# A change to a kernel

A Trainium2 kernel in Tile for eight cores. Each change is traced through the code before it is run; then its result is given, and at the end why.

## The inputs

From the reference program:

~~~python
D_MODEL = 1024
BATCH = 1
SEQ = 2048
DEPTH = 1
N_MEM = 256
HEAD_DIM = 64
SB_HEADS = 6
DSA_HEADS = 6
MEM_HEADS = 4
SB_W = SB_HEADS * HEAD_DIM
DSA_W = DSA_HEADS * HEAD_DIM
MEM_W = MEM_HEADS * HEAD_DIM
MIX_W = SB_W + DSA_W + MEM_W
KV_RANK = 128
IDX_HEADS = 8
IDX_DIM = 32
TOPK_MAX = 256
N_BUCKETS = 32
MAX_DISTANCE = 128
BLOCK_Q = 128
RMS_EPS = 1e-6
IN_SPLITS = (SB_W, SB_W, SB_W, SB_W,
             DSA_W, KV_RANK, DSA_W, IDX_HEADS * IDX_DIM, IDX_DIM, IDX_HEADS,
             MEM_W, MEM_W)
IN_COLS = sum(IN_SPLITS)
kernel_name = "hymba_sb_dsa_mem_hybrid"
_drawn_inputs = setup_float32
def setup_float32(seed: int = 0) -> dict:
    key = jax.random.key(0)
    ks = jax.random.split(key, 12)
    f32 = jnp.float32
    x = jax.random.normal(ks[0], (BATCH, SEQ, D_MODEL), f32)
    mem = jax.random.normal(ks[1], (BATCH, N_MEM, D_MODEL), f32)
    pre_norm_g = 1.0 + 0.05 * jax.random.normal(ks[2], (DEPTH, D_MODEL), f32)
    post_norm_g = 1.0 + 0.05 * jax.random.normal(ks[3], (DEPTH, D_MODEL), f32)
    w_in = jax.random.normal(ks[4], (DEPTH, D_MODEL, IN_COLS), f32) * D_MODEL ** -0.5
    w_uk = jax.random.normal(ks[5], (DEPTH, KV_RANK, DSA_HEADS, HEAD_DIM), f32) * KV_RANK ** -0.5
    w_uv = jax.random.normal(ks[6], (DEPTH, KV_RANK, DSA_HEADS, HEAD_DIM), f32) * KV_RANK ** -0.5
    kv_norm_g = 1.0 + 0.05 * jax.random.normal(ks[7], (DEPTH, KV_RANK), f32)
    w_mem_kv = jax.random.normal(ks[8], (DEPTH, D_MODEL, 2 * MEM_W), f32) * D_MODEL ** -0.5
    w_out = jax.random.normal(ks[9], (DEPTH, MIX_W, D_MODEL), f32) * MIX_W ** -0.5
    rel_bias = 0.5 * jax.random.normal(ks[10], (N_BUCKETS, DSA_HEADS), f32)
    return {"x": x, "mem": mem, "pre_norm_g": pre_norm_g, "post_norm_g": post_norm_g,
            "w_in": w_in, "w_uk": w_uk, "w_uv": w_uv, "kv_norm_g": kv_norm_g,
            "w_mem_kv": w_mem_kv, "w_out": w_out, "rel_bias": rel_bias}
def setup_float32(seed=0):
    import zlib
    import numpy as np
    out = dict(_drawn_inputs(seed))
    spreads = {}
    factors = {'kv_norm_g': 4.053}
    for name, (base, spread) in spreads.items():
        noise = np.random.default_rng([zlib.crc32(name.encode()), seed]).standard_normal(out[name].shape)
        drawn = base * np.exp(spread * noise) if base else spread * noise
        out[name] = __import__('jax').numpy.asarray(drawn.astype(out[name].dtype))
    for name, factor in factors.items():
        out[name] = (out[name] * factor).astype(out[name].dtype)
    return out
def setup_inputs():
    return {k: jnp.asarray(v).astype(jnp.bfloat16) for k, v in setup_float32(0).items()}
~~~

## The kernel

This version passes the check below. Parts that the changes do not touch are left out, as marked.

~~~python
import contextlib
import math
import numpy as np
import ml_dtypes
import concourse.bass as bass
import concourse.tile as tile
from concourse import mybir
from concourse.alu_op_type import AluOpType as A
AF = mybir.ActivationFunctionType
F32 = mybir.dt.float32
BF = mybir.dt.bfloat16
FH = mybir.dt.float16
FR = mybir.dt.float32r
PSUM = bass.MemoryType.PSUM
DRAM = bass.MemoryType.DRAM
ET = mybir.EngineType
D = 1024
S = 2048
NQ = 256
HD = 64
EPS = 1e-6
TOPK = 256
N_COARSE = 7
N_FINE = 10
C_SBQ, C_SBK, C_SBV, C_SBG = 0, 384, 768, 1152
C_DQ, C_CKV, C_DG, C_IQ, C_IK, C_IW, C_MQ, C_MG = 1536, 1920, 2048, 2432, 2688, 2720, 2728, 2984
NCOL = 3240
def input_shard_spec():
    return {"w_mem_kv": (None, None, ("core_a", "core_b", "hbm"))}
def _bucket(n):
    n = np.maximum(n, 0)
    nf = np.maximum(n, 1).astype(np.float32)
    large = 16 + (np.log(nf / np.float32(16)) / np.float32(math.log(8.0)) * np.float32(16)).astype(np.int32)
    return np.where(n < 16, n, np.minimum(large, 31))
def _consts():
    bf = ml_dtypes.bfloat16
    p = np.arange(128)
    ident = np.eye(128, dtype=np.float32)
# ... lines 39 to 65 left out
def kernel(tc, ins, outs):
# ... lines 67 to 70 left out
    carry_d = nc.inline_tensor(carry_np, "k_carry")
# ... lines 72 to 78 left out
    NT = noff[16]
    pid = nc.sync.partition_id()
    evs = [0]
    def evac(out_, in_, scale=None):
        evs[0] += 1
        if evs[0] % 2:
            if scale is None:
                return nc.vector.tensor_copy(out_, in_)
            else:
                return nc.vector.tensor_scalar(out_, in_, scale, None, A.mult)
        else:
            return nc.scalar.activation(out_, in_, AF.Copy, scale=1.0 if scale is None else scale)
    def held(on, f, *args, **kw):
        one = f(*args, **kw)
        for o in on if isinstance(on, list) else [on]:
            tc.add_manual_dep(one.ins, o.ins.name, mybir.DependencyInfo(
                mybir.DependencyClass.Sync, mybir.DependencyReason.DATA), reason="held")
        return one
    stack = contextlib.ExitStack()
    with stack:
        per = stack.enter_context(tc.tile_pool(name="per", bufs=1))
        tmp = stack.enter_context(tc.tile_pool(name="tmp", bufs=2))
        rl = stack.enter_context(tc.tile_pool(name="rl", bufs=8))
        ov = stack.enter_context(tc.tile_pool(name="ov", bufs=1))
        ps = stack.enter_context(tc.tile_pool(name="ps", bufs=1, space=PSUM))
        def bank(shape, dt, nm, b):
            return ps.tile(shape, dt, name=nm, offset=2048 * b)
        MSG = 768 + 256 + 256 + 256 + 128
        com = per.tile([128, 336], BF, name="com")
        core = per.tile([128, 1056], BF, name="core")
        Qa = per.tile([128, 6, 256], BF, name="Qa")
        msgall = per.tile([128, 8, MSG], BF, name="msgall")
        qlat = per.tile([128, 6, 256], BF, name="qlat")
        mqT = per.tile([128, 2, 256], BF, name="mqT")
        gate = per.tile([128, 8, 256], BF, name="gate")
        mix = per.tile([128, 8, 256], BF, name="mix")
        iq4 = per.tile([128, 4, 8, 16], FR, name="iq4")
        identh = per.tile([128, 128], FH, name="identh")
        Wall = per.tile([128, 16, 32], FH, name="Wall")
        Dt = per.tile([128, 6, 32], BF, name="Dt")
        ones = per.tile([128, 64], BF, name="ones")
        zer = per.tile([128, 512], BF, name="zer")
        wuv = per.tile([128, 6, 64], BF, name="wuv")
        rstd = per.tile([128, 4], F32, name="rstd")
        mhalf = per.tile([128, 1], F32, name="mhalf")
        kvg = per.tile([128, 2], F32, name="kvg")
        hl = per.tile([128, 1], F32, name="hl")
        preg = per.tile([128, 8], BF, name="preg")
        pregf = per.tile([128, 8], F32, name="pregf")
        kvgb = per.tile([128, 1], BF, name="kvgb")
        rb = per.tile([32, 6], BF, name="rb")
        rb31 = per.tile([32, 6], BF, name="rb31")
        rbd = per.tile([32, 6], BF, name="rbd")
        ss = per.tile([128, 4], F32, name="ss")
        css = per.tile([128, 2], F32, name="css")
        am = per.tile([128, 8], F32, name="am")
        ident, tri, selc = com[:, 0:128], com[:, 128:256], com[:, 256:272]
        Mq, sbm, sb01 = core[:, 0:1024], core[:, 1024:1040], core[:, 1040:1056]
        ejb = com[:, 288:336]
        o_ = [0]
        def place(nbytes):
            a = o_[0]
            o_[0] += (nbytes + 31) // 32 * 32
            return a
        O_WQ = place(32768)
        O_WK = place(14336)
        O_WI = place(4736)
        O_XKT = place(4096)
        O_XQ = place(4096)
        O_MEM = place(4096)
        O_MT = place(4096)
        O_WM = place(2048)
        O_MSG = place(3328)
        O_KT = place(1536)
        O_IK = place(1024)
        place(256)
        O_XQT = place(4096)
        O_WU = place(4096)
        O_KE = place(12288)
        O_KO = place(12288)
        O_IKA = place(8192)
        O_S = place(12288)
        O_SB = place(6144)
        O_J = place(6144)
        def ovt(shape, dt, nm, off):
            return ov.tile(shape, dt, name=nm, offset=off)
        wq = ovt([128, 8, 2048], BF, "wq", O_WQ)
        wk = ovt([128, 8, 896], BF, "wk", O_WK)
        wi_ = ovt([128, 8, 296], BF, "wi_", O_WI)
        xkT = ovt([128, 8, 256], FH, "xkT", O_XKT)
        xq = ovt([128, 2, 1024], BF, "xq", O_XQ)
        xqT = ovt([128, 8, 256], FH, "xqT", O_XQT)
        memx = ovt([128, 2, 1024], BF, "memx", O_MEM)
        mT = ovt([128, 8, 256], BF, "mT", O_MT)
        wm = ovt([128, 8, 2, 64], BF, "wm", O_WM)
        msg = ovt([128, MSG], BF, "msg", O_MSG)
        kT = ovt([128, 3, 256], BF, "kT", O_KT)
        ik = ovt([128, 256], FR, "ik", O_IK)
# ... lines 177 to 179 left out
        KE = ovt([128, 3, 2048], BF, "KE", O_KE)
        KO = ovt([128, 3, 2048], BF, "KO", O_KO)
        ikall = ovt([128, 8, 256], FR, "ikall", O_IKA)
        xk = ovt([128, 2, 1024], BF, "xk", O_S)
        jks = [ovt([128, 1024], BF, f"jk{i}", O_J + 2048 + 2048 * i) for i in range(2)]
        xns = [ovt([128, 1024], FH, f"xn{i}", O_S + 8192 + 2048 * i) for i in range(2)]
        wxk = ovt([128, 8, 128], BF, "wxk", O_S + 4096)
        wxw = ovt([128, 8, 128], BF, "wxw", O_S + 6144)
        x2 = ins["x"][0]
        wi = ins["w_in"][0].rearrange("(k p) c -> p k c", p=128)
        nc.sync.dma_start(xk[:], x2[bass.ds(pid * 256, 256), :].rearrange("(a p) d -> p a d", p=128))
        nc.sync.dma_start(com[:], com_d[:, :])
        xs = x2.rearrange("(i e) d -> i e d", e=8)
        nc.sync.dma_start(xq[:], xs[:, bass.ds(pid, 1), :].rearrange("(a p) e d -> p a (e d)", p=128))
        nc.sync.dma_start(preg[:], ins["pre_norm_g"][0].rearrange("(k p) -> p k", p=128),
                          allow_slow_non_contiguous=True)
        nc.sync.dma_start(wi_[:], wi[:, :, C_IQ:C_MQ])
        nc.sync.dma_start(KE[64:96, 0, :], carry_d[:, :])
        nc.sync.dma_start(rb[:], ins["rel_bias"][:, :])
        nc.sync.dma_start(rb31[:], ins["rel_bias"][31:32, :].partition_broadcast(32))
        oh = ovt([32, 32 * 128], BF, "oh", O_SB)
        nc.sync.dma_start(oh[:], oh_d[bass.ds(pid, 1), :, :].rearrange("a p c -> p (a c)"))
        nc.sync.dma_start(wk[:, :, 0:384], wi[:, :, C_SBK:C_SBV])
        nc.sync.dma_start(wk[:, :, 384:768], wi[:, :, C_SBV:C_SBG])
        nc.sync.dma_start(wk[:, :, 768:896], wi[:, :, C_CKV:C_DG])
        nc.sync.dma_start(memx[:], ins["mem"][0].rearrange("(a p) d -> p a d", p=128))
        nc.sync.dma_start(wm[:, :, 0, :], ins["w_mem_kv"][0].rearrange("(k p) c -> p k c", p=128))
        nc.vector.memset(mhalf[:], -0.5)
        nc.vector.memset(ones[:], 1.0)
        nc.vector.memset(zer[:], 0.0)
        nc.vector.tensor_copy(identh[:], ident)
        nc.vector.memset(Wall[:].rearrange("p g m -> p (g m)").bitcast(F32), 0.0)
        nc.vector.memset(Qa[:].rearrange("p h q -> p (h q)").bitcast(F32), 0.0)
        nc.vector.tensor_copy(hl[:], com[:, 272:273])
        nc.vector.tensor_copy(pregf[:], preg[:])
        lastn = [None, None]
        def normT(src, i0, xt):
            for a in range(2):
                jk = jks[a]
                nc.scalar.activation(jk[:], src[:, a, :], AF.Square, accum_out=ss[:, i0 + a:i0 + a + 1])
                ms = tmp.tile([128, 1], F32, tag="ms", name="ms")
                nc.vector.tensor_scalar(ms[:], ss[:, i0 + a:i0 + a + 1], 1.0 / D, EPS, A.mult, A.add)
                lastn[0] = nc.gpsimd.tensor_tensor(rstd[:, i0 + a:i0 + a + 1], ms[:], mhalf[:, 0:1], A.pow)
                xn = xns[a]
                nc.vector.tensor_scalar(xn[:], src[:, a, :], rstd[:, i0 + a:i0 + a + 1], None, A.mult)
                pt = bank([128, 8, 128], FH, "pt", 2 + a)
                for k in range(8):
                    nc.tensor.transpose(pt[:, k, :], xn[:, k * 128:(k + 1) * 128], identh[:])
                lastn[1] = nc.vector.tensor_tensor(
                    xt[:, :, a * 128:(a + 1) * 128], pt[:],
                    pregf[:].unsqueeze(2).broadcast_to([128, 8, 128]), A.mult)
        pai = [0]
        def pa(early=0):
            pai[0] += 1
            b = (pai[0] % 3, (0, 1, 4, 5, 6, 7)[pai[0] % 6])[early]
            return bank([128, 512], F32, f"pa{pai[0]}", b)
        def nb3():
            pai[0] += 1
            return pai[0] % 3
        def projT(xt, lhs, outp):
            for k in range(8):
                nc.tensor.matmul(outp, lhs(k), xt[:, k, :], start=(k == 0), stop=(k == 7))
        normT(xk, 0, xkT)
        nc.gpsimd.tensor_copy(wxk[:].rearrange("p k (c d) -> p k c d", c=4),
                              wi_[:, :, 256:288].unsqueeze(2).broadcast_to([128, 8, 4, 32]))
        pk = pa(True)
        projT(xkT, lambda k: wxk[:, k, :], pk[:, 0:256])
        e_ik = evac(ik[:], pk[:, 0:256])
        held(e_ik, nc.sync.dma_start, wq[:, :, 0:384], wi[:, :, C_SBQ:C_SBK])
        held(e_ik, nc.sync.dma_start, core[:], core_d[bass.ds(pid, 1), :, :].rearrange("a p c -> p (a c)"))
        normT(xq, 2, xqT)
        nc.gpsimd.tensor_copy(wxw[:].rearrange("p k (h q) -> p k h q", q=16),
                              wi_[:, :, 288:296].unsqueeze(3).broadcast_to([128, 8, 8, 16]))
        with tc.issue_after(lastn[0].ins):
            for T_, t, r in ((KE, 0, 96), (KE, 2, 96), (KE, 1, 64), (KO, 0, 32), (KO, 2, 32), (KO, 1, 0)):
                nc.gpsimd.memset(T_[r:r + 32, t, :].bitcast(F32), 0.0)
        with tc.issue_after(lastn[1].ins):
            for T_, t, r in ((KE, 1, 96), (KE, 2, 64), (KO, 0, 0), (KO, 1, 32), (KO, 2, 0)):
                nc.vector.tensor_copy(T_[r:r + 32, t, :], KE[64:96, 0, :])
        for i in range(2):
            pk = pa(True)
            projT(xqT, lambda k: wi_[:, k, 128 * i:128 * i + 128], pk[:, 0:256])
            pv4 = pk[:, 0:256].rearrange("p (g r q) -> p g r q", r=4, q=16)
            for hh in range(4):
                for r in range(4):
                    dst = iq4[32 * r:32 * r + 32, :, 4 * i + hh, :]
                    if i == 0:
                        nc.scalar.activation(dst, pv4[32 * hh:32 * hh + 32, :, r, :], AF.Copy)
                    else:
                        nc.vector.tensor_copy(dst, pv4[32 * hh:32 * hh + 32, :, r, :])
        nc.vector.tensor_tensor(rbd[:], rb[:], rb31[:], A.subtract)
        pk = pa(True)
        for il in range(32):
            nc.tensor.matmul(pk[:, il * 6:il * 6 + 6], oh[:, il * 128:il * 128 + 128], rbd[:], start=True, stop=True)
        nc.vector.tensor_copy(Dt[:], pk[:, 0:192].rearrange("p (i h) -> p h i", h=6))
        pk = pa(True)
        projT(xqT, lambda k: wxw[:, k, :], pk[:, 0:256])
        pkv = pk[:, 0:256].rearrange("p (b e r q) -> p b e r q", e=2, r=4, q=16)
        wv = Wall[:].rearrange("p (b e r) m -> p b e r m", e=2, r=4)
        for e in range(2):
            for b in range(2):
                nc.vector.scalar_tensor_tensor(
                    wv[:, b, e, :, 16 * e:16 * e + 16], pkv[:, b, e, :, :], 1.0 / 16.0,
                    selc.unsqueeze(1).broadcast_to([128, 4, 16]), A.mult, A.mult)
        for t in range(3):
            pk = pa(True)
            projT(xkT, lambda k: wk[:, k, 128 * t:128 * t + 128], pk[:, 0:256])
            e_kt = evac(kT[:, t, :], pk[:, 0:256])
        held(e_kt, nc.sync.dma_start, wq[:, :, 768:1152], wi[:, :, C_DQ:C_CKV])
        held(e_kt, nc.sync.dma_start, wuk[:], ins["w_uk"][0].rearrange("r h d -> r (h d)"))
        held(e_kt, nc.sync.dma_start, wuvr[:], ins["w_uv"][0].rearrange("r h d -> r (h d)"))
        held(e_kt, nc.sync.dma_start, kvgb[:], ins["kv_norm_g"][0].rearrange("(p o) -> p o", o=1),
                          allow_slow_non_contiguous=True)
        held(e_kt, nc.sync.dma_start, wq[:, :, 1536:2048], wi[:, :, C_MQ:NCOL])
        held(e_kt, nc.sync.dma_start, wq[:, :, 384:768], wi[:, :, C_SBG:C_DQ])
        held(e_kt, nc.sync.dma_start, wq[:, :, 1152:1536], wi[:, :, C_DG:C_IQ])
        with tc.collective(replica_groups=groups,
                           shared_outs=[ikall[:], KE[0:64, :, :], KO[64:128, :, :], msgall[:]], sems=4) as cc:
            s0, s1, s2, s3 = cc.sems
            n0 = cc.remote_dma_broadcast_einops(ikall[:], ik[:], remote_sem=s0, repeat="R p k -> S p R k")
            n1 = cc.remote_dma_broadcast_einops(KE[0:64, :, :], kT[0:64, :, :], remote_sem=s1,
                                                repeat="R p h k -> S p h (R k)")
            n2 = cc.remote_dma_broadcast_einops(KO[64:128, :, :], kT[64:128, :, :], remote_sem=s2,
                                                repeat="R p h k -> S p h (R k)")
            cc.wait_inc(s0, n0, acquire=[ikall[:]])
            cc.wait_inc(s1, n1, acquire=[KE[0:64, :, :]])
            cc.wait_inc(s2, n2, acquire=[KO[64:128, :, :]])
            s_t = [ovt([128, 1024], F32, "s0", O_S), ovt([128, 2048], F32, "s1", O_S + 4096)]
            sb_t = [ovt([128, 1024], BF, "sb0", O_SB), ovt([128, 2048], BF, "sb1", O_SB + 2048)]
            pdi = [0]
            def scores(qt, kc, ci):
                sps = bank([128, 512], F32, f"sps{ci}", 3)
                full = 128 * (8 * qt + 1) >= 512 * (kc + 1)
                if not full:
                    nc.tensor.matmul(sps[:], zer[:, 0:128], zer[:, 0:512], start=True, stop=False,
                                     skip_group_check=True)
                for gb in range(2):
                    rts = []
                    for r in range(4):
                        g = qt * 8 + gb * 4 + r
                        lim = min(512, 128 * (g + 1) - 512 * kc)
                        if lim <= 0:
                            continue
                        pdi[0] += 1
                        pd = bank([128, 512], F32, f"pd{pdi[0]}", 4 + pdi[0] % 4)
                        rhs = ikall[32 * r:32 * r + 32, 2 * kc:2 * kc + 2, :].rearrange("p a k -> p (a k)")
                        nc.tensor.matmul(pd[:, 0:lim], iq4[32 * r:32 * r + 32, g // 4, :, :].rearrange("p h q -> p (h q)"),
                                         rhs[:, 0:lim], start=True, stop=True, tile_position=(32 * r, 0))
                        rt = rl.tile([128, 512], FH, tag="rt", name="rt")
                        if pdi[0] % 5 in (0, 2):
                            ev = nc.vector.tensor_scalar(rt[:, 0:lim], pd[:, 0:lim], 0.0, None, A.max)
                        else:
                            ev = nc.scalar.activation(rt[:, 0:lim], pd[:, 0:lim], AF.Relu)
                        rts.append((g, r, lim, rt, ev))
                    for g, r, lim, rt, ev in rts:
                        held([x[4] for x in rts], nc.tensor.matmul, sps[32 * r:32 * r + 32, 0:lim], Wall[:, g, :], rt[:, 0:lim],
                                         start=(full and gb == 0), stop=False, skip_group_check=True,
                                         tile_position=(0, 32 * r))
                nc.vector.tensor_reduce(am[:, ci:ci + 1], sps[:], mybir.AxisListType.X, A.max,
                                        apply_absolute_value=True)
                dst = s_t[qt][:, kc * 512:kc * 512 + 512]
                kk = kc - 2 * qt
                if kk >= 0:
                    nc.vector.tensor_tensor(dst, sps[:], Mq[:, kk * 512:kk * 512 + 512], A.add)
                else:
                    nc.scalar.activation(dst, sps[:], AF.Copy)
                nc.scalar.activation(sb_t[qt][:, kc * 512:kc * 512 + 512], dst, AF.Copy)
            for ci, (qt, kc) in enumerate(((0, 0), (0, 1), (1, 0), (1, 1), (1, 2), (1, 3))):
                scores(qt, kc, ci)
            mV = msg[:, 0:768].rearrange("p (a c) -> p a c", a=2)
            mC = msg[:, 768:1024].rearrange("p (a c) -> p a c", a=2)
            mCT = msg[:, 1024:1280]
            mMT = msg[:, 1280:1536]
            for a in range(2):
                pk = pa()
                for k in range(8):
                    nc.tensor.matmul(pk[:], xkT[:, k, a * 128:(a + 1) * 128], wk[:, k, 384:896],
                                     start=(k == 0), stop=(k == 7))
                evac(mV[:, a, :], pk[:, 0:384])
                jk = jks[a]
                nc.scalar.activation(jk[:, 0:128], pk[:, 384:512], AF.Square, accum_out=css[:, a:a + 1])
                ms = tmp.tile([128, 1], F32, tag="ms", name="ms")
                nc.vector.tensor_scalar(ms[:], css[:, a:a + 1], 1.0 / 128, EPS, A.mult, A.add)
                rs = tmp.tile([128, 1], F32, tag="rs", name="rs")
                nc.gpsimd.tensor_tensor(rs[:], ms[:], mhalf[:, 0:1], A.pow)
                nc.vector.tensor_scalar(mC[:, a, :], pk[:, 384:512], rs[:], None, A.mult)
            pt = bank([128, 8, 128], BF, "ptc", nb3())
            for a in range(2):
                nc.tensor.transpose(pt[:, a, :], mC[:, a, :], ident)
            nc.vector.tensor_copy(mCT, pt[:, 0:2, :].rearrange("p a c -> p (a c)"))
            for t in range(3):
                pk = pa()
                projT(xqT, lambda k: wq[:, k, 128 * t:128 * t + 128], pk[:, 0:256])
                nc.vector.tensor_scalar(Qa[0:64, 2 * t, :], pk[0:64, 0:256], 0.125, None, A.mult)
                nc.scalar.activation(Qa[64:128, 2 * t + 1, :], pk[64:128, 0:256], AF.Copy, scale=0.125)
            for a in range(2):
                pt = bank([128, 8, 128], BF, f"ptm{a}", nb3())
                for k in range(8):
                    nc.tensor.transpose(pt[:, k, :], memx[:, a, k * 128:(k + 1) * 128], ident)
                nc.scalar.activation(mT[:, :, a * 128:(a + 1) * 128], pt[:], AF.Copy)
            nc.gpsimd.tensor_copy(wm[:, :, 1, :], wm[:, :, 0, :])
            pk = pa()
            projT(mT, lambda k: wm[:, k, :, :].rearrange("p a c -> p (a c)"), pk[:, 0:256])
            evac(mMT, pk[:, 0:256])
            pk = pa()
            for a in range(2):
                for k in range(8):
                    nc.tensor.matmul(pk[:, a * 64:a * 64 + 64], mT[:, k, a * 128:(a + 1) * 128], wm[:, k, 0, :],
                                     start=(k == 0), stop=(k == 7))
            e_msg = evac(msg[:, 1536:1664], pk[:, 0:128])
            n3 = cc.remote_dma_broadcast_einops(msgall[:], msg[:], remote_sem=s3, repeat="R p k -> S p R k")
            cc.wait_inc(s3, n3, acquire=[msgall[:]])
        def KQ(h):
            return (KE if h % 2 == 0 else KO), h // 2, 64 * (h % 2)
        def Vk(j, c0, c1):
            return msgall[:, j // 2, (j % 2) * 384 + c0:(j % 2) * 384 + c1]
        SP = ovt([128, 6, NT], BF, "SP", O_WK)
        last_sp = []
        for j in range(16):
            n, o = nn[j], noff[j]
            for t in range(3):
                u = 3 * j + t
                pz = bank([128, 2, 256], F32, f"pza{u}", 4 + u % 4)
                for e in range(2):
                    h = 2 * t + e
                    K, tt, r = KQ(h)
                    nc.tensor.matmul(pz[:, e, 0:n], K[:, tt, j * 128:(j + 1) * 128], Qa[:, h, 16 * j:256],
                                     start=(e == 0), stop=(e == 1), skip_group_check=True)
                last_sp.append(nc.scalar.activation(SP[:, 2 * t:2 * t + 2, o:o + n], pz[:, :, 0:n], AF.Softplus))
            nc.gpsimd.tensor_tensor(SP[:, :, o:o + 16], SP[:, :, o:o + 16],
                                    sb01.unsqueeze(1).broadcast_to([128, 6, 16]), A.mult)
        tc_after = contextlib.ExitStack()
        for one in last_sp[-4:]:
            tc_after.enter_context(tc.issue_after(one.ins))
        nc.vector.tensor_copy(kvg[:, 0:1], kvgb[:])
        nc.vector.tensor_scalar(kvg[:, 1:2], kvg[:, 0:1], 0.125, None, A.mult)
        nc.vector.tensor_scalar(wuv[:].rearrange("p h d -> p (h d)"), wuvr[:], kvg[:, 0:1], None, A.mult)
        pt = bank([128, 8, 128], BF, "ptu", nb3())
        for t in range(3):
            nc.tensor.transpose(pt[:, t, :], wuk[:, t * 128:(t + 1) * 128], ident)
        nc.vector.tensor_copy(wukT[:], pt[:, 0:3, :])
        for t in range(3):
            pk = pa()
            projT(xqT, lambda k: wq[:, k, 768 + 128 * t:768 + 128 * t + 128], pk[:, 0:256])
            dq = tmp.tile([128, 256], BF, tag="dq", name="dq")
            evac(dq[:], pk[:, 0:256])
            for e in range(2):
                pq = pa()
                nc.tensor.matmul(pq[:, 0:256], wukT[64 * e:64 * e + 64, t, :], dq[64 * e:64 * e + 64, :],
                                 start=True, stop=True)
                nc.vector.tensor_scalar(qlat[:, 2 * t + e, :], pq[:, 0:256], kvg[:, 1:2], None, A.mult)
        for t in range(2):
            pk = pa()
            projT(xqT, lambda k: wq[:, k, 1536 + 128 * t:1536 + 128 * t + 128], pk[:, 0:256])
            evac(mqT[:, t, :], pk[:, 0:256], scale=0.125)
        with tc_after:
            pc = bank([128, 2, 256], F32, "pc", 3)
            pos = {0: (2, 0), 2: (3, 0), 1: (0, 0), 3: (1, 0), 4: (2, 1), 5: (0, 1)}
            started = set()
            for j in range(16):
                n, o = nn[j], noff[j]
                for h in range(6):
                    c, s = pos[h]
                    held(last_sp[-4:], nc.tensor.matmul, pc[32 * c:32 * c + 32, s, 16 * j:256],
                         ejb[:, 16 - j:48 - j], SP[:, h, o:o + n],
                         start=(c not in started), stop=False, skip_group_check=True,
                         tile_position=(0, 32 * c))
                    started.add(c)
            ths = []
            for s in range(2):
                th = tmp.tile([128, 256], BF, tag="th", name="th")
                for r0, r1 in ((0, 128),) if s == 0 else ((0, 32), (64, 96)):
                    nc.scalar.activation(th[r0:r1, :], pc[r0:r1, s, :], AF.Copy, scale=hl[r0:r1, :])
                ths.append(th)
            for h in range(6):
                c, s = pos[h]
                sl = slice(32 * c, 32 * c + 32)
                nc.vector.tensor_tensor(Qa[sl, h, :], pc[sl, s, :], ths[s][sl, :], A.subtract)
            sm = per.tile([128, 64], F32, name="sm")
            sc = iter(range(64))
            def col():
                i = next(sc)
                return sm[:, i:i + 1]
            L = [1024, 2048]
            junk = [ovt([128, 1024], BF, "junk0", O_J), ovt([128, 2048], BF, "junk1", O_J + 2048)]
            sh_t = [ovt([128, 1024], FH, "sh0", O_SB), ovt([128, 2048], FH, "sh1", O_SB + 2048)]
            W, mid, cnt, stp, hw, rhw, nb, midf = [[col() for _ in range(2)] for _ in range(8)]
            for q in range(2):
                a0, a1 = (0, 2) if q == 0 else (2, 6)
                nc.vector.tensor_reduce(W[q], am[:, a0:a1], mybir.AxisListType.X, A.max)
                nc.vector.tensor_scalar(W[q], W[q], 1.0001, 1e-20, A.mult, A.add)
                nc.vector.memset(mid[q], 0.0)
                nc.vector.memset(midf[q], 1.02)
            def step(q, src, m, width, last):
                nc.vector.tensor_scalar(junk[q][:], src, m, 0.0, A.is_ge, A.add, accum_out=cnt[q])
                nc.vector.tensor_scalar(stp[q], cnt[q], float(TOPK), 1.0 if last else 0.5, A.is_ge, A.subtract)
                nc.vector.scalar_tensor_tensor(m, stp[q], width, m, A.mult, A.add)
            wid = per.tile([128, 2, N_COARSE], F32, name="wid")
            for q in range(2):
                for i in range(N_COARSE):
                    nc.vector.tensor_scalar(wid[:, q, i:i + 1], W[q], 0.5 ** i, None, A.mult)
                nc.vector.tensor_scalar(hw[q], W[q], 0.5 ** N_COARSE + 0.5 ** 8.9, None, A.mult)
                nc.vector.reciprocal(rhw[q], hw[q])
            for it in range(N_COARSE):
                for q in range(2):
                    step(q, sb_t[q][:], mid[q], wid[:, q, it:it + 1], False)
            for q in range(2):
                nc.vector.scalar_tensor_tensor(nb[q], mid[q], -1.0, rhw[q], A.mult, A.mult)
                nc.vector.tensor_scalar(nb[q], nb[q], 1.0, None, A.add)
                nc.scalar.activation(sh_t[q][:], s_t[q][:], AF.Relu, scale=rhw[q], bias=nb[q])
            for it in range(N_FINE):
                for q in range(2):
                    step(q, sh_t[q][:], midf[q], 0.5 ** it, it == N_FINE - 1)
            for t in (6, 7, 0, 1, 2, 3, 4, 5):
                c0 = 384 + 128 * t if t < 3 else (1152 + 128 * (t - 3) if t < 6 else 1792 + 128 * (t - 6))
                pk = pa()
                projT(xqT, lambda k: wq[:, k, c0:c0 + 128], pk[:, 0:256])
                tg = tmp.tile([128, 256], F32, tag="tg", name="tg")
                nc.scalar.activation(tg[:], pk[:, 0:256], AF.Tanh, scale=0.5)
                nc.vector.scalar_tensor_tensor(gate[:, t, :], tg[:], 1.0, pk[:, 0:256], A.add, A.mult)
            pm_ = ovt([128, 2, 4, 256], BF, "pm_", O_IKA)
            for m in range(2):
                pl = bank([128, 4, 256], F32, "plm", 0)
                for h in range(4):
                    r = 64 * (h % 2)
                    nc.tensor.matmul(pl[:, 2 * (h % 2) + h // 2, :],
                                     msgall[r:r + 64, h, 1280 + m * 128:1280 + m * 128 + 128],
                                     mqT[r:r + 64, h // 2, :], start=True, stop=True, skip_group_check=True)
                nc.scalar.activation(pm_[:, m, :, :], pl[:], AF.Exp)
            po2 = bank([128, 2, 256], F32, "po2", 2)
            ls2 = bank([128, 2, 256], F32, "ls2", 3)
            sto = set()
            for m in range(2):
                for h in range(4):
                    e = h % 2
                    vv = msgall[:, 4 + h, 1536 + m * 64:1536 + m * 64 + 64]
                    nc.tensor.matmul(po2[64 * e:64 * e + 64, h // 2, :], vv, pm_[:, m, 2 * (h % 2) + h // 2, :],
                                     start=(e not in sto), stop=False, skip_group_check=True)
                    nc.tensor.matmul(ls2[64 * e:64 * e + 64, h // 2, :], ones[:], pm_[:, m, 2 * (h % 2) + h // 2, :],
# ... lines 519 to 553 left out
            PP = ovt([128, 6, NT], BF, "PP", O_WQ)
# ... lines 555 to 587 left out
            for q in range(2):
# ... lines 589 to 633 left out
                s1 = tmp.tile([128, 1], F32, tag="ms", name="s1")
                nc.scalar.activation(jk[:], py[:], AF.Square, accum_out=s1[:])
                s1b = tmp.tile([128, 1], F32, tag="s1b", name="s1b")
                nc.vector.tensor_scalar(s1b[:], s1[:], 1.0 / D, EPS, A.mult, A.add)
                s2 = tmp.tile([128, 1], F32, tag="rs", name="s2")
# ... lines 639 to 650 left out
~~~

## The check

Each version is built for the chip and then run in the instruction-level simulator with its race detector on. The run must end, and the outputs must be finite and agree with the reference within bounds. A version can fail by a data race, a semaphore race, a deadlock, NaN or inf, wrong values, a read of memory that it has not written, or a refusal by the build. The simulator fills memory that was never written with NaN and refuses most reads of bytes that still belong to an earlier tile. Tile gives a tile its slot at its first write; tiles of one tag take their slots in the order in which the code first writes them, while other ready work may be reordered; a deadlock over slots is found when the kernel is built.

## Change 1, to the kernel above

~~~diff
--- before.py
+++ after.py
@@ -231,11 +231,11 @@
         pai = [0]
         def pa(early=0):
             pai[0] += 1
-            b = (pai[0] % 3, (0, 1, 4, 5, 6, 7)[pai[0] % 6])[early]
+            b = (pai[0] % 2, (0, 1, 4, 5, 6, 7)[pai[0] % 6])[early]
             return bank([128, 512], F32, f"pa{pai[0]}", b)
         def nb3():
             pai[0] += 1
-            return pai[0] % 3
+            return pai[0] % 2
         def projT(xt, lhs, outp):
             for k in range(8):
                 nc.tensor.matmul(outp, lhs(k), xt[:, k, :], start=(k == 0), stop=(k == 7))
@@ -253,9 +253,6 @@
         with tc.issue_after(lastn[0].ins):
             for T_, t, r in ((KE, 0, 96), (KE, 2, 96), (KE, 1, 64), (KO, 0, 32), (KO, 2, 32), (KO, 1, 0)):
                 nc.gpsimd.memset(T_[r:r + 32, t, :].bitcast(F32), 0.0)
-        with tc.issue_after(lastn[1].ins):
-            for T_, t, r in ((KE, 1, 96), (KE, 2, 64), (KO, 0, 0), (KO, 1, 32), (KO, 2, 0)):
-                nc.vector.tensor_copy(T_[r:r + 32, t, :], KE[64:96, 0, :])
         for i in range(2):
             pk = pa(True)
             projT(xqT, lambda k: wi_[:, k, 128 * i:128 * i + 128], pk[:, 0:256])
@@ -293,6 +290,8 @@
         held(e_kt, nc.sync.dma_start, wq[:, :, 1536:2048], wi[:, :, C_MQ:NCOL])
         held(e_kt, nc.sync.dma_start, wq[:, :, 384:768], wi[:, :, C_SBG:C_DQ])
         held(e_kt, nc.sync.dma_start, wq[:, :, 1152:1536], wi[:, :, C_DG:C_IQ])
+        for T_, t, r in ((KE, 1, 96), (KE, 2, 64), (KO, 0, 0), (KO, 1, 32), (KO, 2, 0)):
+            held(e_kt, nc.sync.dma_start, T_[r:r + 32, t, :], carry_d[:, :])
         with tc.collective(replica_groups=groups,
                            shared_outs=[ikall[:], KE[0:64, :, :], KO[64:128, :, :], msgall[:]], sems=4) as cc:
             s0, s1, s2, s3 = cc.sems
@@ -306,35 +305,109 @@
             cc.wait_inc(s2, n2, acquire=[KO[64:128, :, :]])
             s_t = [ovt([128, 1024], F32, "s0", O_S), ovt([128, 2048], F32, "s1", O_S + 4096)]
             sb_t = [ovt([128, 1024], BF, "sb0", O_SB), ovt([128, 2048], BF, "sb1", O_SB + 2048)]
+            def pin(one):
+                return tc.keep_in_program_order(one)
+            mV = msg[:, 0:768].rearrange("p (a c) -> p a c", a=2)
+            mC = msg[:, 768:1024].rearrange("p (a c) -> p a c", a=2)
+            mCT = msg[:, 1024:1280]
+            mMT = msg[:, 1280:1536]
+            vpk = {}
+            def f_v(a, half):
+                if half == 0:
+                    vpk[a] = pa()
+                pk = vpk[a]
+                for k in range(4 * half, 4 * half + 4):
+                    pin(nc.tensor.matmul(pk[:], xkT[:, k, a * 128:(a + 1) * 128], wk[:, k, 384:896],
+                                         start=(k == 0), stop=(k == 7)))
+                if half == 0:
+                    return
+                jk = jks[a]
+                nc.scalar.activation(jk[:, 0:128], pk[:, 384:512], AF.Square, accum_out=css[:, a:a + 1])
+                nc.scalar.activation(mV[:, a, :], pk[:, 0:384], AF.Copy)
+                ms = tmp.tile([128, 1], F32, tag="ms", name="ms")
+                nc.vector.tensor_scalar(ms[:], css[:, a:a + 1], 1.0 / 128, EPS, A.mult, A.add)
+                rs = tmp.tile([128, 1], F32, tag="rs", name="rs")
+                nc.gpsimd.tensor_tensor(rs[:], ms[:], mhalf[:, 0:1], A.pow)
+                nc.vector.tensor_scalar(mC[:, a, :], pk[:, 384:512], rs[:], None, A.mult)
+            def f_sbq(t):
+                pk = pa()
+                for k in range(8):
+                    pin(nc.tensor.matmul(pk[:, 0:256], wq[:, k, 128 * t:128 * t + 128], xqT[:, k, :],
+                                         start=(k == 0), stop=(k == 7)))
+                nc.vector.tensor_scalar(Qa[0:64, 2 * t, :], pk[0:64, 0:256], 0.125, None, A.mult)
+                nc.scalar.activation(Qa[64:128, 2 * t + 1, :], pk[64:128, 0:256], AF.Copy, scale=0.125)
+            def f_mt(a):
+                pt = bank([128, 8, 128], BF, f"ptm{a}", nb3())
+                for k in range(8):
+                    pin(nc.tensor.transpose(pt[:, k, :], memx[:, a, k * 128:(k + 1) * 128], ident))
+                nc.scalar.activation(mT[:, :, a * 128:(a + 1) * 128], pt[:], AF.Copy)
+            def f_ct():
+                pt = bank([128, 8, 128], BF, "ptc", nb3())
+                for a in range(2):
+                    pin(nc.tensor.transpose(pt[:, a, :], mC[:, a, :], ident))
+                nc.vector.tensor_copy(mCT, pt[:, 0:2, :].rearrange("p a c -> p (a c)"))
+            nc.gpsimd.tensor_copy(wm[:, :, 1, :], wm[:, :, 0, :])
+            def f_mk():
+                pk = pa()
+                for k in range(8):
+                    pin(nc.tensor.matmul(pk[:, 0:256], wm[:, k, :, :].rearrange("p a c -> p (a c)"), mT[:, k, :],
+                                         start=(k == 0), stop=(k == 7)))
+                evac(mMT, pk[:, 0:256])
+            def f_mn():
+                pk = pa()
+                for a in range(2):
+                    for k in range(8):
+                        pin(nc.tensor.matmul(pk[:, a * 64:a * 64 + 64], mT[:, k, a * 128:(a + 1) * 128],
+                                             wm[:, k, 0, :], start=(k == 0), stop=(k == 7)))
+                evac(msg[:, 1536:1664], pk[:, 0:128])
+            fillers = [lambda: f_v(0, 0), lambda: f_v(0, 1), lambda: f_v(1, 0), lambda: f_v(1, 1),
+                       lambda: f_mt(0), lambda: f_mt(1), lambda: f_sbq(0), lambda: f_sbq(1), lambda: f_sbq(2),
+                       f_ct, f_mk, f_mn]
             pdi = [0]
-            def scores(qt, kc, ci):
-                sps = bank([128, 512], F32, f"sps{ci}", 3)
-                full = 128 * (8 * qt + 1) >= 512 * (kc + 1)
-                if not full:
-                    nc.tensor.matmul(sps[:], zer[:, 0:128], zer[:, 0:512], start=True, stop=False,
-                                     skip_group_check=True)
+            batches = []
+            for ci, (qt, kc) in enumerate(((0, 0), (0, 1), (1, 0), (1, 1), (1, 2), (1, 3))):
                 for gb in range(2):
-                    rts = []
+                    gs = []
                     for r in range(4):
                         g = qt * 8 + gb * 4 + r
                         lim = min(512, 128 * (g + 1) - 512 * kc)
-                        if lim <= 0:
-                            continue
-                        pdi[0] += 1
-                        pd = bank([128, 512], F32, f"pd{pdi[0]}", 4 + pdi[0] % 4)
-                        rhs = ikall[32 * r:32 * r + 32, 2 * kc:2 * kc + 2, :].rearrange("p a k -> p (a k)")
-                        nc.tensor.matmul(pd[:, 0:lim], iq4[32 * r:32 * r + 32, g // 4, :, :].rearrange("p h q -> p (h q)"),
-                                         rhs[:, 0:lim], start=True, stop=True, tile_position=(32 * r, 0))
-                        rt = rl.tile([128, 512], FH, tag="rt", name="rt")
-                        if pdi[0] % 5 in (0, 2):
-                            ev = nc.vector.tensor_scalar(rt[:, 0:lim], pd[:, 0:lim], 0.0, None, A.max)
-                        else:
-                            ev = nc.scalar.activation(rt[:, 0:lim], pd[:, 0:lim], AF.Relu)
-                        rts.append((g, r, lim, rt, ev))
-                    for g, r, lim, rt, ev in rts:
-                        held([x[4] for x in rts], nc.tensor.matmul, sps[32 * r:32 * r + 32, 0:lim], Wall[:, g, :], rt[:, 0:lim],
+                        if lim > 0:
+                            gs.append((g, r, lim))
+                    if gs:
+                        batches.append((ci, qt, kc, gb, gs))
+            def dots(b):
+                ci, qt, kc, gb, gs = b
+                rts = []
+                for g, r, lim in gs:
+                    pdi[0] += 1
+                    pd = bank([128, 512], F32, f"pd{pdi[0]}", 4 + pdi[0] % 4)
+                    rhs = ikall[32 * r:32 * r + 32, 2 * kc:2 * kc + 2, :].rearrange("p a k -> p (a k)")
+                    pin(nc.tensor.matmul(
+                        pd[:, 0:lim], iq4[32 * r:32 * r + 32, g // 4, :, :].rearrange("p h q -> p (h q)"),
+                        rhs[:, 0:lim], start=True, stop=True, tile_position=(32 * r, 0)))
+                    rt = rl.tile([128, 512], FH, tag="rt", name="rt")
+                    if pdi[0] % 5 in (0, 2):
+                        nc.vector.tensor_scalar(rt[:, 0:lim], pd[:, 0:lim], 0.0, None, A.max)
+                    else:
+                        nc.scalar.activation(rt[:, 0:lim], pd[:, 0:lim], AF.Relu)
+                    rts.append((g, r, lim, rt))
+                return rts
+            cur = {}
+            def heads(b, rts, end):
+                ci, qt, kc, gb, gs = b
+                full = 128 * (8 * qt + 1) >= 512 * (kc + 1)
+                if ci not in cur:
+                    cur[ci] = bank([128, 512], F32, f"sps{ci}", 2 + ci % 2)
+                    if not full:
+                        pin(nc.tensor.matmul(cur[ci][:], zer[:, 0:128], zer[:, 0:512], start=True, stop=False,
+                                             skip_group_check=True))
+                sps = cur[ci]
+                for g, r, lim, rt in rts:
+                    pin(nc.tensor.matmul(sps[32 * r:32 * r + 32, 0:lim], Wall[:, g, :], rt[:, 0:lim],
                                          start=(full and gb == 0), stop=False, skip_group_check=True,
-                                         tile_position=(0, 32 * r))
+                                         tile_position=(0, 32 * r)))
+                if not end:
+                    return
                 nc.vector.tensor_reduce(am[:, ci:ci + 1], sps[:], mybir.AxisListType.X, A.max,
                                         apply_absolute_value=True)
                 dst = s_t[qt][:, kc * 512:kc * 512 + 512]
@@ -343,50 +416,22 @@
                     nc.vector.tensor_tensor(dst, sps[:], Mq[:, kk * 512:kk * 512 + 512], A.add)
                 else:
                     nc.scalar.activation(dst, sps[:], AF.Copy)
-                nc.scalar.activation(sb_t[qt][:, kc * 512:kc * 512 + 512], dst, AF.Copy)
-            for ci, (qt, kc) in enumerate(((0, 0), (0, 1), (1, 0), (1, 1), (1, 2), (1, 3))):
-                scores(qt, kc, ci)
-            mV = msg[:, 0:768].rearrange("p (a c) -> p a c", a=2)
-            mC = msg[:, 768:1024].rearrange("p (a c) -> p a c", a=2)
-            mCT = msg[:, 1024:1280]
-            mMT = msg[:, 1280:1536]
-            for a in range(2):
-                pk = pa()
-                for k in range(8):
-                    nc.tensor.matmul(pk[:], xkT[:, k, a * 128:(a + 1) * 128], wk[:, k, 384:896],
-                                     start=(k == 0), stop=(k == 7))
-                evac(mV[:, a, :], pk[:, 0:384])
-                jk = jks[a]
-                nc.scalar.activation(jk[:, 0:128], pk[:, 384:512], AF.Square, accum_out=css[:, a:a + 1])
-                ms = tmp.tile([128, 1], F32, tag="ms", name="ms")
-                nc.vector.tensor_scalar(ms[:], css[:, a:a + 1], 1.0 / 128, EPS, A.mult, A.add)
-                rs = tmp.tile([128, 1], F32, tag="rs", name="rs")
-                nc.gpsimd.tensor_tensor(rs[:], ms[:], mhalf[:, 0:1], A.pow)
-                nc.vector.tensor_scalar(mC[:, a, :], pk[:, 384:512], rs[:], None, A.mult)
-            pt = bank([128, 8, 128], BF, "ptc", nb3())
-            for a in range(2):
-                nc.tensor.transpose(pt[:, a, :], mC[:, a, :], ident)
-            nc.vector.tensor_copy(mCT, pt[:, 0:2, :].rearrange("p a c -> p (a c)"))
-            for t in range(3):
-                pk = pa()
-                projT(xqT, lambda k: wq[:, k, 128 * t:128 * t + 128], pk[:, 0:256])
-                nc.vector.tensor_scalar(Qa[0:64, 2 * t, :], pk[0:64, 0:256], 0.125, None, A.mult)
-                nc.scalar.activation(Qa[64:128, 2 * t + 1, :], pk[64:128, 0:256], AF.Copy, scale=0.125)
-            for a in range(2):
-                pt = bank([128, 8, 128], BF, f"ptm{a}", nb3())
-                for k in range(8):
-                    nc.tensor.transpose(pt[:, k, :], memx[:, a, k * 128:(k + 1) * 128], ident)
-                nc.scalar.activation(mT[:, :, a * 128:(a + 1) * 128], pt[:], AF.Copy)
-            nc.gpsimd.tensor_copy(wm[:, :, 1, :], wm[:, :, 0, :])
-            pk = pa()
-            projT(mT, lambda k: wm[:, k, :, :].rearrange("p a c -> p (a c)"), pk[:, 0:256])
-            evac(mMT, pk[:, 0:256])
-            pk = pa()
-            for a in range(2):
-                for k in range(8):
-                    nc.tensor.matmul(pk[:, a * 64:a * 64 + 64], mT[:, k, a * 128:(a + 1) * 128], wm[:, k, 0, :],
-                                     start=(k == 0), stop=(k == 7))
-            e_msg = evac(msg[:, 1536:1664], pk[:, 0:128])
+                dsb = sb_t[qt][:, kc * 512:kc * 512 + 512]
+                if ci < 4:
+                    nc.gpsimd.tensor_copy(dsb, dst)
+                else:
+                    nc.scalar.activation(dsb, dst, AF.Copy)
+            prev = None
+            for bi, b in enumerate(batches):
+                rts = dots(b)
+                if prev is not None:
+                    heads(prev[0], prev[1], prev[0][0] != b[0])
+                prev = (b, rts)
+                if fillers:
+                    fillers.pop(0)()
+            heads(prev[0], prev[1], True)
+            for f in fillers:
+                f()
             n3 = cc.remote_dma_broadcast_einops(msgall[:], msg[:], remote_sem=s3, repeat="R p k -> S p R k")
             cc.wait_inc(s3, n3, acquire=[msgall[:]])
         def KQ(h):
~~~

### Trace

**Step 1. Hunks in order.**
- `pa`/`nb3`: the late bank choice goes from `% 3` (banks 0, 1, 2) to `% 2` (banks 0, 1).
- Five vector copies of the carry rows inside `KE`/`KO` go.
- Five `nc.sync.dma_start(T_[r:r + 32, t, :], carry_d[:, :])` held on `e_kt` replace them.
- `scores` becomes `dots` and `heads`; the message work becomes twelve fillers; PE work is pinned; `sps` uses banks 2 and 3; `held` goes from the head matmuls.
- The bf16 copy of the scores goes to `nc.gpsimd.tensor_copy` for `ci < 4`. The straight-line message code and `e_msg` go.

**Step 2. Two late banks.** Could two live tiles need one bank? In the fillers each `pa` or `nb3` adds one, so banks alternate 0, 1. `vpk[0]` is opened in filler 0 and finished in filler 1. Between them run `dots` and `heads`, which take banks 4–7 and 2–3, so nothing takes a bank from the open group. In the `dq` loop, `pk` is bank x, the first `pq` is 1−x and the second `pq` is x again. `pk` has been read into `dq` before the second `pq`, in code order. `plm` is `[128, 4, 256]` F32, 4096 bytes, banks 0 and 1, and follows the gate readers. No printed use keeps two `pa` tiles open and takes a third. Uses in lines 519 to 650 are not shown.

**Step 3. Carry rows.** Are all 32-row blocks outside the broadcast covered? Memsets cover KE t0/96, t2/96, t1/64 and KO t0/32, t2/32, t1/0. The DMAs cover KE t1/96, t2/64 and KO t0/0, t1/32, t2/0. KE t0/64 keeps `nc.sync.dma_start(KE[64:96, 0, :], carry_d[:, :])`. That makes 6 + 6 blocks: KE rows 64–127 and KO rows 0–63 for three t. The broadcasts write KE 0:64 and KO 64:128, disjoint from these.

Shape and dtype match the printed first load of `carry_d` into 32 rows by 2048, so the plain sync DMA needs no cast. Each destination steps partitions in dim 0 only. The score matmuls through `KQ` read these tiles, and Tile puts their DMA waits there.

**Step 4. The hold on `e_kt`.** Could the sync queue block itself? `e_kt` is the evacuation of `kT` for t = 2. It needs `wk[:, :, 0:384]` and `xkT`, whose loads stand earlier and are not held on it. The dependency runs one way.

**Step 5. Batches.** For (0,0): gb 0 has limits 128, 256, 384, 512, and gb 1 has four of 512. For (0,1): gb 0 gives g = 3 a limit of 0 and drops out; gb 1 gives 128 to 512. (1,0) and (1,1) have two full batches each. (1,2) has gb 0 with 128 to 512 and gb 1 with 512. (1,3) has gb 1 only, since g = 11 gives 0. The total is 2+1+2+2+2+1 = 10. Ten fillers run in the loop; `f_mk` and `f_mn` run in the last `for f in fillers`.

**Step 6. `heads` and its end flag.** On trip 1, `dots` of (0, gb 1) runs, then `heads` of (0, gb 0) with end = (0 != 0), false. On trip 2, b is ci 1, so `heads` of (0, gb 1) ends and reads `sps0`. The last call passes `True`. Each ci ends once.

Is accumulation begun properly? For ci 0, 1, 4, 5 `full` is false (128 < 512, 128 < 1024, 1152 < 1536, 1152 < 2048), so the zero matmul starts the bank. For ci 2 and 3, 1152 ≥ 512 and 1152 ≥ 1024, so `start` is true at gb 0, with limit 512 in each of the four quadrants. The Trainium skill's PSUM page says that a first matmul clears the whole bank over the quadrants written, so each column tile clears its own quadrant only. No other group lives in banks 2 or 3 at that time: `pt` of `normT` is read out before the slot passes on, and ci + 2 reuses a bank after the readers of ci.

**Step 7. Slots of `rt` and pinned order.** `rl` has 8 slots and a batch takes up to 4. With `dots(b)` written and `heads(b-1)` still to come, 8 are live at most. Batch b's evacuations need the slots of b−2, and `heads(b-2)` stands before `dots(b)` in the PE order. The `pd` banks rotate over 4–7; a batch of four reuses banks whose readers wrote the previous batch's `rt`, which wait on earlier heads only. No backward edge appears. Whether `keep_in_program_order` does more than its name says is not shown.

**Step 8. The lost `held`.** Did it guard data? Each head matmul reads only its own `rt`, and that read gives the wait. `pd` matmuls use row tiles 32r, and the skill forbids different row tiles writing one bank at once. Each `pd` is its own tile, and a bank passes on only after its evacuation. In `sps` all writers span 128 rows and differ in column tile. The removed waits ordered the PE queue without protecting bytes.

**Step 9. Fillers' operands.** `wm[:, :, 1, :]` is written before the loop by gpsimd, after the DMA of half 0, and read in `f_mk`. `mT` is written by `f_mt(0)` and `f_mt(1)` at trips 4 and 5, then read by the tail. `mC` is made by `f_v(0, 1)` and `f_v(1, 1)` and read by `f_ct` at trip 9. `f_sbq` reads `wq[:, :, 0:384]`, whose load is held on `e_ik`; `Qa` was zeroed earlier and its written halves are unchanged. `msg` is filled over 0:768, 768:1024, 1024:1280, 1280:1536 and 1536:1664 before `n3`.

The transposes of `f_mt` clear bits in their own bank 0 or 1 only, with no group open there, since `f_v(1, 1)` closed its group.

**Step 10. GpSimd copy.** Source `s_t` is F32 in SBUF and the destination `sb_t` is BF in SBUF. The GPSIMD page bars PSUM operands only, and neither is PSUM. `dst` is written by VectorE or ScalarE first and Tile waits.

**Step 11. Overlays.** SP starts at `O_WK` with 6 × 2176 × 2 = 26112 bytes if `nn[j]` is 256 − 16j, as the slices `16 * j:256` show. It covers `wk`, `wi_`, `xkT` and part of `xq`. `f_v` reads the first and third, earlier in code, so SP's first write waits for their release. `s1` over `wxk`, `wxw` and `xn` is unchanged. `jks` at `O_J + 2048` lies past the end of `oh` (8192 bytes from `O_SB`).

**Step 12. Lost names.** `e_msg` has no printed reader. `jk` was bound in `kernel` by the removed loop and is now local to `f_v`, while the final `activation(jk[:], py[:], ...)` reads `jk`. The old `jk` was `jks[1]`, whose bytes `junk1` has taken by then, so that line presumably has its own binding in the unprinted lines 589 to 633; that is not shown. `evac` parity is kept: four calls become two.

**Step 13. Weighing.** No printed line yields a failure. The riskiest new access is the pinned interleave with 8 `rt` slots and alternating `sps` banks. It closes because `heads(prev[0], prev[1], ...)` runs after `dots(b)` and before the next `dots`. The residue is unseen code using `e_msg`, `jk` or three late banks. The forecast is that the check is passed.

Verdict before the run: it passes the check (chance of passing: 77 in 100).

### Result

The version passed the check.

## Why change 1 passed

A near version read memory that it had not written, or went out of bounds:

~~~text
concourse.bass_interp.WorkerFailure: Worker process crashed during simulation: 2 (exit code 1), 6 (exit code 1), 8 (exit code 1)
Worker 2 raised RuntimeError: Attempt to read data for sbuf tensor wm_147 (id: 42) accessed memory that's partially uninitialized
(The other workers' errors are in this exception's `raised`, and on stderr.)
~~~

From that version to this one:

~~~diff
--- before.py
+++ after.py
@@ -347,4 +347,5 @@
                     pin(nc.tensor.transpose(pt[:, a, :], mC[:, a, :], ident))
                 nc.vector.tensor_copy(mCT, pt[:, 0:2, :].rearrange("p a c -> p (a c)"))
+            nc.gpsimd.tensor_copy(wm[:, :, 1, :], wm[:, :, 0, :])
             def f_mk():
                 pk = pa()
~~~

The easiest place to break is the duplicated half of `wm`. The load fills only `wm[:, :, 0, :]`. `f_mk` takes `wm[:, k, :, :].rearrange("p a c -> p (a c)")` as its operand, which is both halves, 128 columns. The change removes the straight-line block that held `nc.gpsimd.tensor_copy(wm[:, :, 1, :], wm[:, :, 0, :])` and puts the same line among the filler definitions, outside any filler. It is therefore emitted before the batch loop, while `f_mk` is emitted after it, and Tile orders that read behind the write.

The near version differs by that one line. No printed code then writes half 1, and its run stopped with `sbuf tensor wm_147` "partially uninitialized". The message names the tensor, not the reader. The reader is likely `f_mk`, since `f_mn` takes only `wm[:, k, 0, :]`. The deciding rule is the check's: a version can fail by a read of memory that it has not written.

The interleave holds as well. Each of the ten batches takes four `rt` tiles, and `heads` of the previous batch follows `dots` of the current one, so at most the 8 slots of `rl` are live. Batch b reuses the slots of batch b−2, whose `heads` were already emitted.

On a chip. No chip run of this version is shown, and a pass in the simulator leaves that open.

The trace in hindsight. The forecast was right. Step 9 decided it: it found the gpsimd writer of `wm[:, :, 1, :]` ahead of the read in `f_mk`, the line whose absence stopped the near version. Step 7 rightly closed the slot ring.

Step 8 is false in "In `sps` all writers span 128 rows and differ in column tile": the zero matmul writes the whole bank, and for ci 0, 2, 3 and 4 the gb 0 and gb 1 matmuls of one r share column tile 32r.

Steps 2 and 12 left open the unprinted users of three late banks, `jk` and `e_msg`; the pass settles these for the simulator. Step 7 also left the exact meaning of `keep_in_program_order` open; the pass shows only that this use builds and runs.

To carry over. When straight-line code is split into deferred closures, check that each one-off preparation beside it, such as filling the second half of a duplicated operand, is still emitted before the closure that reads it.
